# A change to a kernel

A Trainium2 kernel in raw Bass. Each change is traced through the code before it is run; then its result is given, and at the end why.

## The inputs

From the reference program:

~~~python
D_MODEL = 1024
BATCH = 1
SEQ = 512
DEPTH = 1
DEC_BATCH = 1
DEC_SEQ = 1024
PAST_LEN = 128
H_RET = 8
DK_RET = 64
DV_RET = 64
RET_CHUNK = 128
H_MLA = 4
MLA_Q_RANK = 256
MLA_KV_RANK = 128
MLA_NOPE = 128
MLA_ROPE = 64
MLA_V = 128
Q_BLOCK = 128
ROPE_BASE = 10000.0
D_MIX = H_RET * DV_RET + H_MLA * MLA_V
D_IN = 2 * H_RET * DK_RET + 2 * H_RET * DV_RET + MLA_Q_RANK + MLA_KV_RANK + MLA_ROPE
N_GROUPS = 4
EXPERTS_PER_GROUP = 8
N_EXPERTS = N_GROUPS * EXPERTS_PER_GROUP
TOP_K = 2
D_EXPERT = 512
MOE_BLOCK = 128
EPS = 1e-6
kernel_name = 'hymba_retnet_mla_hmoe_encoder'
_drawn_inputs = setup_inputs
def setup_inputs(seed: int = 0) -> dict:
    key = jax.random.key(seed)
    ks = jax.random.split(key, 20)
    f32 = jnp.float32
    nrm = lambda k, shape, scale: jax.random.normal(k, shape, f32) * scale
    base_decay = -(5.0 + jnp.arange(H_RET, dtype=f32)) * math.log(2.0)
    return {
        'x_prompt': nrm(ks[0], (BATCH, SEQ, D_MODEL), 1.0),
        'x_sample': nrm(ks[1], (DEC_BATCH, DEC_SEQ, D_MODEL), 1.0),
        'g_mix': 1.0 + nrm(ks[2], (DEPTH, D_MODEL), 0.01),
        'w_in': nrm(ks[3], (DEPTH, D_MODEL, D_IN), D_MODEL ** -0.5),
        'ret_log_decay': base_decay[None, None, :] + nrm(ks[4], (DEPTH, 2, H_RET), 0.1),
        'ret_gn_g': 1.0 + nrm(ks[5], (DEPTH, H_RET * DV_RET), 0.01),
        'mla_q_norm_g': 1.0 + nrm(ks[6], (DEPTH, MLA_Q_RANK), 0.01),
        'w_q_up': nrm(ks[7], (DEPTH, MLA_Q_RANK, H_MLA * (MLA_NOPE + MLA_ROPE)), MLA_Q_RANK ** -0.5),
        'mla_kv_norm_g': 1.0 + nrm(ks[8], (DEPTH, MLA_KV_RANK), 0.01),
        'w_kv_up': nrm(ks[9], (DEPTH, MLA_KV_RANK, H_MLA * (MLA_NOPE + MLA_V)), MLA_KV_RANK ** -0.5),
        'w_out': nrm(ks[10], (DEPTH, D_MIX, D_MODEL), D_MIX ** -0.5),
        'g_ffn': 1.0 + nrm(ks[11], (DEPTH, D_MODEL), 0.01),
        'w_router_group': nrm(ks[12], (DEPTH, D_MODEL, N_GROUPS), D_MODEL ** -0.5),
        'w_router_expert': nrm(ks[13], (DEPTH, D_MODEL, N_EXPERTS), D_MODEL ** -0.5),
        'w_exp_gate': nrm(ks[14], (DEPTH, N_EXPERTS, D_MODEL, D_EXPERT), D_MODEL ** -0.5),
        'w_exp_up': nrm(ks[15], (DEPTH, N_EXPERTS, D_MODEL, D_EXPERT), D_MODEL ** -0.5),
        'w_exp_down': nrm(ks[16], (DEPTH, N_EXPERTS, D_EXPERT, D_MODEL), D_EXPERT ** -0.5),
        'g_final': 1.0 + nrm(ks[17], (D_MODEL,), 0.01),
    }
def setup_inputs(seed=0):
    import zlib
    import numpy as np
    out = dict(_drawn_inputs(seed))
    spreads = {}
    factors = {'g_mix': 3.03,
     'ret_gn_g': 5.763,
     'mla_q_norm_g': 8.0,
     'mla_kv_norm_g': 7.256,
     'g_ffn': 3.097,
     'g_final': 5.744}
    for name, (base, spread) in spreads.items():
        noise = np.random.default_rng([zlib.crc32(name.encode()), seed]).standard_normal(out[name].shape)
        drawn = base * np.exp(spread * noise) if base else spread * noise
        out[name] = __import__('jax').numpy.asarray(drawn.astype(out[name].dtype))
    for name, factor in factors.items():
        out[name] = (out[name] * factor).astype(out[name].dtype)
    return out
~~~

## The kernel

This version passes the check below. Parts that the changes do not touch are left out, as marked.

~~~python
from contextlib import ExitStack
import numpy as np
import concourse.bass as bass
from concourse import mybir
F32 = mybir.dt.float32
F32R = mybir.dt.float32r
BF16 = mybir.dt.bfloat16
I32 = mybir.dt.int32
U32 = mybir.dt.uint32
ALU = mybir.AluOpType
ACT = mybir.ActivationFunctionType
AX = mybir.AxisListType
P = 128
D = 1024
KD = D // P
SEQS = ((0, 4), (4, 8))
TILES = 12
TOK = TILES * P
HR, DR = 8, 64
# ... lines 20 to 27 left out
class Steps:
    def __init__(self, eng, sem, per):
        self.eng, self.sem, self.per, self.base, self.n = eng, sem, per, 0, 0
    def begin(self, i):
        self.base, self.n = i * self.per, 0
    def end(self):
        assert self.n == self.per, (self.n, self.per)
    def done(self, ins):
# ... lines 36 to 43 left out
    for half in (0, 1):
        body(0, half, False)
    with eng.Fori(1, tiles // 2 - 1) as r:
        for half in (0, 1):
            body(r, half, False)
    for half in (0, 1):
        body(tiles // 2 - 1, half, half == 1)
def settle_waits(eng, tick):
    eng.sem_inc(tick, 1)
def three_passes(pe, out, st_hi, st_lo, mv_hi, mv_lo, first, last):
    pe.matmul(out, st_hi, mv_hi, start=first, stop=False)
    pe.matmul(out, st_hi, mv_lo, start=False, stop=False)
    return pe.matmul(out, st_lo, mv_hi, start=False, stop=last)
def phase_sems(nc, ctx):
    sems = []
    def clear():
# ... lines 60 to 66 left out
def phase_project(nc, x_all, w_in, g_mix, g_q, g_kv, rope, ident_d, log_decay, gn_g, dist_d, index_d, span_d, mid, mixT):
    with ExitStack() as ctx:
        def sb(name, shape, dt=F32):
            return ctx.enter_context(nc.sbuf_tensor("a_" + name, shape, dt))
        sems = phase_sems(nc, ctx)
        def sem(name):
            return phase_sem(nc, sems, "a_" + name)
        N = TILES
        NST = 6
        HW = DR // 2
        w_hi, w_lo = sb("w_hi", [P, 3, KD, 512], F32R), sb("w_lo", [P, 3, KD, 512], F32R)
        x_sb = sb("x_sb", [P, 2, D])
        xT_hi, xT_lo = sb("xT_hi", [P, 2, D], F32R), sb("xT_lo", [P, 2, D], F32R)
        late = sb("late", [P, NST, 512])
# ... lines 81 to 90 left out
        ident = sb("ident", [P, P])
# ... lines 92 to 101 left out
        gate = [late[:, i] for i in range(2)]
# ... lines 103 to 122 left out
        s_whi, s_wlo = sem("whi"), sem("wlo")
        s_x = [sem("x0"), sem("x1")]
        s_xt, s_hi, s_lo = sem("xt"), sem("hi"), sem("lo")
# ... lines 126 to 138 left out
        s_pg, s_gate, s_gate2 = sem("pg"), sem("gate"), sem("gate2")
# ... lines 140 to 144 left out
        for first, tiles in SEQS:
# ... lines 146 to 156 left out
        def _(sp):
# ... lines 158 to 163 left out
            def load_w(m):
                k, cols, _, _, raw = piece(m)
# ... lines 166 to 219 left out
        def _(pool):
            nc.gpsimd.memset(eps[:], EPS).then_inc(s_eps, 1)
            w_v = w_in.rearrange("(p k) n -> p k n", k=KD)
            for m in range(2 * KD, 5 * KD):
                k, cols, _, _, raw = piece(m)
# ... lines 225 to 248 left out
        def _(pe):
# ... lines 250 to 258 left out
            def project(g, n, out, ks):
                w = COLS[g][1]
                for k in ks:
                    if n == (0 if g in (V, K) else N):
                        pe.wait_ge(s_wlo, g * KD + k + 1)
                    rows = slice(k * P, (k + 1) * P)
# ... lines 265 to 282 left out
            def scores(t, odd):
# ... lines 284 to 292 left out
                rows = slice(odd * DR, (odd + 1) * DR)
                for pair in range(HR // 2):
                    cols = slice(pair * P, (pair + 1) * P)
# ... lines 296 to 563 left out
        def _(dve):
            def lo_of_x(n):
                for b in range(2):
                    cols = slice(b * 512, (b + 1) * 512)
# ... lines 568 to 623 left out
            def scan(t, part):
# ... lines 625 to 627 left out
                for i in due:
                    _, rows, a, b = scan_steps[i]
# ... lines 630 to 784 left out
W_QN, W_KT, W_VT, W_QR, W_CAT = 0, 1024, 1536, 2048, 2560
def phase_latent(nc, mid, w_cat, w_out, rope, ident_d, mixT, w_fold):
    SCALE = float(NOPE + ROPE) ** -0.5
    BLK = TILES // 4
    with ExitStack() as ctx:
        def sb(name, shape, dt=F32):
            return ctx.enter_context(nc.sbuf_tensor("c_" + name, shape, dt))
        sems = phase_sems(nc, ctx)
        def sem(name):
            return phase_sem(nc, sems, "c_" + name)
        ident = sb("ident", [P, P])
        angles = sb("angles", [P, TILES, 2, DR])
        work = sb("work", [P, 4096])
        w_hi, w_lo = sb("w_hi", [P, W_CAT], F32R), sb("w_lo", [P, W_CAT], F32R)
# ... lines 799 to 806 left out
        nmax, total, share = (sb(n, [P, 2]) for n in ("nmax", "total", "share"))
# ... lines 808 to 822 left out
        s_whi, s_wlo, s_ohi, s_olo = sem("whi"), sem("wlo"), sem("ohi"), sem("olo")
# ... lines 824 to 830 left out
        s_s, s_peak, s_exp, s_share, s_pn = sem("s"), sem("peak"), sem("exp"), sem("share"), sem("pn")
# ... lines 832 to 836 left out
        NU = len(units)
        halves = [SEQS[s][1] // 4 for s, _, _, _ in units]
        done = [sum(halves[:u]) for u in range(NU + 1)]
# ... lines 840 to 873 left out
        def _(pe):
# ... lines 875 to 892 left out
            def queries(b):
                pe.wait_ge(s_mlo, 2)
                cols = slice(b * 512, (b + 1) * 512)
# ... lines 896 to 904 left out
            def rotary(n):
                pe.wait_ge(s_wlo, 2)
                pe.wait_ge(s_vhi if n % 2 == 0 else s_vlo, n // 2 + 1)
                for j in range(2):
                    for k in range(2):
                        cols = slice((2 * n + j) * P, (2 * n + j + 1) * P)
# ... lines 911 to 928 left out
            def fold(h):
# ... lines 930 to 933 left out
                rows = slice(W_VT + h * P, W_VT + (h + 1) * P)
                for c in range(2):
                    cols = slice(c * 512, (c + 1) * 512)
# ... lines 937 to 961 left out
            def scores(u):
                s, h, b, j = units[u]
                first, tiles = SEQS[s]
# ... lines 965 to 988 left out
            def weigh(g):
                s, h, b = groups[g]
                first, tiles = SEQS[s]
# ... lines 992 to 1010 left out
        def _(act):
            act.wait_ge(s_w, 16)
            nc.scalar.copy(w_hi[:, 0:W_VT], w_raw[:, 0:W_VT]).then_inc(s_whi, 1)
            def split_tile(t):
                act.wait_ge(s_ct[t % 3], 16 * (t // 3 + 1))
                cols = slice(t * P, (t + 1) * P)
                x3 = stage[t % 3].rearrange("p (k i) -> p k i", k=4)
                nc.scalar.copy(cq_hi[:, :, cols], x3[:, 0:2, :])
                nc.scalar.copy(key_hi[:, :, cols], x3[:, 2:4, :]).then_inc(s_chi, 1)
# ... lines 1020 to 1023 left out
            def take_values(b):
                act.wait_ge(s_v, 2 * b + 1)
                nc.scalar.copy(v_hi[:, 4 * b:4 * b + 4, :].rearrange("p t d -> p (t d)"), po[:]).then_inc(s_vhi, 1)
# ... lines 1027 to 1042 left out
            def split_out(h):
# ... lines 1044 to 1048 left out
                nc.scalar.copy(w_hi[:, 0:1024], o_raw[h % 2]).then_inc(s_ohi, 1)
# ... lines 1050 to 1059 left out
            nc.scalar.activation(w_hi[:, W_QR:W_CAT], w_raw[:, W_QR:W_CAT], ACT.Copy, scale=SCALE).then_inc(s_whi, 1)
# ... lines 1061 to 1107 left out
            def take_hi(u):
                g, j = u // 4, u % 4
                for i, c in enumerate(banks(u)):
                    act.wait_ge(s_pt, done[u] + i + 1)
# ... lines 1112 to 1116 left out
            def take_out(g):
# ... lines 1118 to 1122 left out
                nc.scalar.copy(oT[:, g % 2, :], po[:]).then_inc(s_oev, 1)
# ... lines 1124 to 1132 left out
        def _(dve):
            nc.vector.memset(key_lo[DR:P, 1, :].bitcast(F32), 0.0).then_inc(s_zero, 1)
            dve.wait_ge(s_whi, 1)
            nc.vector.tensor_tensor(w_lo[:, 0:W_VT], w_raw[:, 0:W_VT], w_hi[:, 0:W_VT].bitcast(F32),
                                    ALU.subtract).then_inc(s_wlo, 1)
            def split_tile(t):
                dve.wait_ge(s_chi, t + 1)
                cols = slice(t * P, (t + 1) * P)
# ... lines 1141 to 1145 left out
                nc.vector.tensor_tensor(key_lo[0:DR, 1, cols], x3[0:DR, 3, :], key_hi[0:DR, 1, cols].bitcast(F32),
                                        ALU.subtract).then_inc(s_clo, 1)
            def take_m(c):
                cols = slice(c * 512, (c + 1) * 512)
                dve.wait_ge(s_mhi, c + 1)
                nc.vector.scalar_tensor_tensor(out=m_lo[:, cols], in0=pt[:, cols], scalar=SCALE,
                                               in1=m_hi[:, cols].bitcast(F32), op0=ALU.mult,
                                               op1=ALU.subtract).then_inc(s_mlo, 1)
# ... lines 1154 to 1157 left out
            def take_queries(b):
                for h in range(HM):
                    cols = slice(b * 512, (b + 1) * 512)
                    dve.wait_ge(s_qhi, HM * b + h + 1)
                    nc.vector.tensor_tensor(q_lo[:, h, cols], ps[h // 2][:, (h % 2) * 512:(h % 2 + 1) * 512],
                                            q_hi[:, h, cols].bitcast(F32), ALU.subtract).then_inc(s_qlo, 1)
# ... lines 1164 to 1180 left out
            def rot_lo(n):
                dve.wait_ge(s_rhi, n + 1)
                hi, lo = (rot[:, n % 2, :, :, a * DR:(a + 1) * DR] for a in range(2))
                nc.vector.tensor_tensor(lo, lo, hi, ALU.subtract).then_inc(s_rlo, 1)
            def split_out(h):
                dve.wait_ge(s_ohi, h + 1)
                nc.vector.tensor_tensor(w_lo[:, 0:1024], o_raw[h % 2], w_hi[:, 0:1024].bitcast(F32),
                                        ALU.subtract).then_inc(s_olo, 1)
# ... lines 1189 to 1194 left out
            nc.vector.scalar_tensor_tensor(out=w_lo[:, W_QR:W_CAT], in0=w_raw[:, W_QR:W_CAT], scalar=SCALE,
                                           in1=w_hi[:, W_QR:W_CAT].bitcast(F32), op0=ALU.mult,
                                           op1=ALU.subtract).then_inc(s_wlo, 1)
# ... lines 1198 to 1234 left out
            def normalize(u):
# ... lines 1236 to 1238 left out
                nc.vector.reciprocal(share[:, one], total[:, one]).then_inc(s_share, 1)
                dve.wait_ge(s_share, u + 1)
                if u >= 2:
                    dve.wait_ge(s_pt, done[u - 1])
                nc.vector.tensor_scalar(pn_sb[u % 2][:, 0:S], p_sb[u % 2][:, 0:S], share[:, one], None,
                                        ALU.mult).then_inc(s_pn, 1)
            def take_lo(u):
                j = u % 4
                for i, c in enumerate(banks(u)):
                    dve.wait_ge(s_phi, done[u] + i + 1)
                    nc.vector.tensor_tensor(pT3_lo[:, 4 * i:4 * i + 4, j * P:(j + 1) * P],
                                            pt[:, c * 512:(c + 1) * 512].rearrange("p (k i) -> p k i", k=4),
                                            pT3_hi[:, 4 * i:4 * i + 4, j * P:(j + 1) * P].bitcast(F32),
                                            ALU.subtract).then_inc(s_plo, 1)
# ... lines 1253 to 1261 left out
NE, NG, EPG = 32, 4, 8
FE = 512
ROWS = TILES * P
MORE = 2 * ROWS // (P + 1)
AHEAD = 5
NBLK = NE + MORE + AHEAD
NEVER = 1.0e30
NOWHERE = 1 << 20
def phase_mix(nc, mixT, x_all, w_out, w_fold, g_ffn, w_rg, w_re, ident_d, route_d, blocks_d, x_mid, h_rows, table,
              gates, blocks, n_pairs, s_tick, s_tock, raw, s_raw0, w_exp, shares):
    with ExitStack() as ctx:
        def sb(name, shape, dt=F32):
            return ctx.enter_context(nc.sbuf_tensor("d_" + name, shape, dt))
        sems = phase_sems(nc, ctx)
        def sem(name):
            return phase_sem(nc, sems, "d_" + name)
        ident = sb("ident", [P, P])
        route = sb("route", [P, 2 * NE + 2 * P])
        e_id, e_grp = route[:, 0:NE], route[:, NE:2 * NE]
        before, ones = route[:, 2 * NE:2 * NE + P], route[:, 2 * NE + P:]
        stage = sb("stage", [P, 3, D])
        w_hi, w_lo = sb("w_hi", [P, KD, D], F32R), sb("w_lo", [P, KD, D], F32R)
# ... lines 1284 to 1288 left out
        x2, h_sb, hT = sb("x2", [P, 2, D]), sb("h_sb", [P, 2, D]), sb("hT", [P, D])
# ... lines 1290 to 1308 left out
        who, gone, base = (sb(n, [P, MORE + AHEAD]) for n in ("who", "gone", "base"))
# ... lines 1310 to 1312 left out
        pp = ctx.enter_context(nc.psum_tensor("d_pp", [P, 512], F32))
        s_const, s_init, s_zero = sem("const"), sem("init"), sem("zero")
        s_raw = [sem(f"raw{i}") for i in range(3)]
        s_whi, s_wlo = sem("whi"), sem("wlo")
        s_in, s_xr = ([sem(f"{n}{i}") for i in range(2)] for n in ("in", "xr"))
        s_mhi, s_mlo, s_po, s_x2, s_sq, s_root, s_rstd, s_h = (
            sem(n) for n in ("mhi", "mlo", "po", "x2", "sq", "root", "rstd", "h"))
        s_ht, s_htev, s_r, s_rev, s_hot, s_pp, s_spot = (sem(n) for n in ("ht", "htev", "r", "rev", "hot", "pp", "spot"))
# ... lines 1321 to 1326 left out
        def _(sp):
            sp.dma_start(ident[:], ident_d).then_inc(s_const, 16)
# ... lines 1329 to 1332 left out
            sp.dma_start(blocks[:].rearrange("p a n -> p (a n)"), blocks_d).then_inc(s_const, 16)
# ... lines 1334 to 1336 left out
            for k in range(KD):
                if k >= 3:
                    sp.wait_ge(s_wlo, k - 2)
# ... lines 1340 to 1357 left out
        def _(pool):
# ... lines 1359 to 1370 left out
            pool.dma_start(table.rearrange("(p n) a -> p (n a)", p=P), empty[:]).then_inc(s_tab[1], 16)
            pool.wait_ge(s_tab[1], 16)
            def tile(r, half, last):
                t = 2 * r + half
                pool.wait_ge(s_x2, t + 1)
                settle_waits(pool, s_tick)
                pool.dma_start(x_mid[t], x2[:, half, :]).then_inc(s_keep[half], 16)
                pool.wait_ge(s_h, t + 1)
                settle_waits(pool, s_tick)
                pool.dma_start(h_rows[t], h_sb[:, half, :]).then_inc(s_keep[half], 16)
                if not (isinstance(t, int) and t == 0):
                    enter(t - 1, 1 - half)
            def enter(t, half):
                pool.wait_ge(s_spot, t + 1)
                settle_waits(pool, s_tick)
                for c in range(2):
                    pool.indirect_dma_start(out=table, out_offset=bass.IndirectOffsetOnAxis(
                        ap=spot_i[:, half, c:c + 1], axis=0), in_=entry[:, half, c, :],
                        in_offset=None).then_inc(s_tab[half], 16)
# ... lines 1390 to 1392 left out
            settle_waits(pool, s_tick)
# ... lines 1394 to 1400 left out
        def _(pe):
            pe.wait_ge(s_const, 96)
            def project(t, half):
                pe.wait_ge(s_mlo, t + 1)
                pe.wait_ge(s_x2, t - 1 if not isinstance(t, int) else max(0, t - 1))
                for b in range(2):
                    for k in range(KD):
                        if isinstance(t, int) and t == 0 and b == 0:
                            pe.wait_ge(s_wlo, k + 1)
                        rows = slice(k * P, (k + 1) * P)
# ... lines 1411 to 1415 left out
            def place_in_queue(t):
                pe.wait_ge(s_hot, t + 1)
                pe.matmul(pp[:, 0:NE], before, hot[:, 2, :], start=True, stop=False)
                pe.matmul(pp[:, 0:NE], ones, seen[:], start=False, stop=True).then_inc(s_pp, 1)
            def tile(r, half, last):
# ... lines 1421 to 1423 left out
                pe.wait_ge(s_h, t + 1)
                pe.wait_ge(s_htev, 2 * t)
                for b in range(2):
# ... lines 1427 to 1429 left out
                    ins.then_inc(s_ht, 1)
# ... lines 1431 to 1441 left out
            pe.matmul(pp[:, 0:NE], ones, seen[:], start=True, stop=True).then_inc(s_count, 1)
        @block.scalar
        def _(act):
            def split(t, r, half):
                act.wait_ge(s_in[half], 16 * (r + 1))
                act.wait_ge(s_po, t - 1 if not isinstance(t, int) else max(0, t - 1))
                nc.scalar.copy(mT_hi[:, half, :], mx[:, half, :]).then_inc(s_mhi, 1)
            split(0, 0, 0)
            for k in range(KD):
                act.wait_ge(s_raw[k % 3], 16 * (k // 3 + 1))
                nc.scalar.copy(w_hi[:, k, :], stage[:, k % 3, :]).then_inc(s_whi, 1)
            split(1, 0, 1)
            act.wait_ge(s_init, 1)
            def tile(r, half, last):
# ... lines 1456 to 1463 left out
                for b in range(2):
                    act.wait_ge(s_ht, 2 * t + b + 1)
                    act.wait_ge(s_r, t)
                    nc.scalar.copy(hT[:, b * 512:(b + 1) * 512], pt[:, b * 512:(b + 1) * 512]).then_inc(s_htev, 1)
# ... lines 1468 to 1472 left out
        def _(dve):
# ... lines 1474 to 1477 left out
            def split(t, half):
                dve.wait_ge(s_mhi, t + 1)
                nc.vector.tensor_tensor(mT_lo[:, half, :], mx[:, half, :], mT_hi[:, half, :].bitcast(F32),
                                        ALU.subtract).then_inc(s_mlo, 1)
            split(0, 0)
            for k in range(KD):
                dve.wait_ge(s_whi, k + 1)
                nc.vector.tensor_tensor(w_lo[:, k, :], stage[:, k % 3, :], w_hi[:, k, :].bitcast(F32),
                                        ALU.subtract).then_inc(s_wlo, 1)
# ... lines 1487 to 1489 left out
            def queue(t, half, again):
# ... lines 1491 to 1498 left out
                queue_steps.chain(nc.vector.scalar_tensor_tensor(out=spot[:], in0=ef[:], scalar=float(ROWS),
# ... lines 1500 to 1507 left out
            def tile(r, half, last):
# ... lines 1509 to 1517 left out
                nc.vector.scalar_tensor_tensor(out=h_sb[:, half, :], in0=x2[:, half, :], scalar=rstd[:, 0:1],
                                               in1=g_row[:], op0=ALU.mult, op1=ALU.mult).then_inc(s_h, 1)
                if not (isinstance(r, int) and r == TILES // 2 - 1):
                    split(t + 2, half)
                if not (isinstance(t, int) and t == 0):
                    queue(t - 1, 1 - half, not (isinstance(t, int) and t == 1))
# ... lines 1524 to 1526 left out
                settle_waits(dve, s_tock)
                steps.chain(nc.vector.max(g8max[:], g8[:]))
                settle_waits(dve, s_tock)
# ... lines 1530 to 1532 left out
                nc.vector.tensor_tensor(lem[:], pr[:, NG:NG + NE], mask[:], ALU.mult).then_inc(s_rev, 1)
                dve.wait_ge(s_rev, t + 1)
                steps.chain(nc.vector.tensor_scalar(pen[:], mask[:], 1.0, NEVER, ALU.subtract, ALU.mult))
                steps.chain(nc.vector.tensor_tensor(lem[:], lem[:], pen[:], ALU.add))
                settle_waits(dve, s_tock)
                steps.chain(nc.vector.max(e8[:], lem[:]))
                settle_waits(dve, s_tock)
# ... lines 1540 to 1554 left out
            nc.vector.tensor_tensor(gx[:], glog[:], gm[:].unsqueeze(2).broadcast_to([P, TILES, NG]), ALU.subtract)
            nc.vector.tensor_tensor(gd[:], elog[:, :, 1], elog[:, :, 0], ALU.subtract).then_inc(s_gexp, 1)
# ... lines 1557 to 1565 left out
            tail.chain(nc.vector.tensor_scalar(many_i[:], pp[:, 0:NE], 1.0, 1.0, ALU.max, ALU.subtract))
            tail.chain(nc.vector.tensor_scalar(many_i[:], many_i[:], 7, None, ALU.logical_shift_right))
            tail.chain(nc.vector.tensor_copy(many[:], many_i[:]))
            tail.chain(nc.vector.tensor_tensor_scan(incl[:], ones[:, 0:NE], many[:], 0.0, ALU.mult, ALU.add))
            shape = [P, MORE + AHEAD, NE]
            tail.chain(nc.vector.tensor_tensor(upto[:], incl[:].unsqueeze(1).broadcast_to(shape),
                                               step_no[:].unsqueeze(2).broadcast_to(shape), ALU.is_le))
            nc.vector.tensor_reduce(who[:], upto[:], AX.X, ALU.add)
            tail.chain(nc.vector.tensor_tensor(uses[:], upto[:], many[:].unsqueeze(1).broadcast_to(shape), ALU.mult))
            nc.vector.tensor_reduce(gone[:], uses[:], AX.X, ALU.add)
            tail.chain(nc.vector.tensor_scalar(who[:], who[:], float(NE - 1), None, ALU.min))
            tail.chain(nc.vector.tensor_tensor(base[:], step_no[:], gone[:], ALU.subtract))
            tail.chain(nc.vector.tensor_scalar(base[:], base[:], 1.0, float(P), ALU.add, ALU.mult))
            tail.chain(nc.vector.scalar_tensor_tensor(out=base[:], in0=who[:], scalar=float(ROWS), in1=base[:],
                                                      op0=ALU.mult, op1=ALU.add))
            nc.vector.tensor_copy(blocks[:, 0, NE:], who[0:1, :])
            nc.vector.tensor_scalar(blocks[:, 1, NE:], base[0:1, :], float(NE * ROWS - P), None, ALU.min)
            tail.chain(nc.vector.tensor_scalar(many_i[:, 0:1], incl[:, NE - 1:NE], float(NE + 1), None, ALU.add))
            tail.chain(nc.vector.tensor_scalar(many_i[:, 0:1], many_i[:, 0:1], 1, None, ALU.logical_shift_right))
            nc.vector.tensor_copy(n_pairs[:, 0:1], many_i[0:1, 0:1])
            tail.chain(nc.vector.tensor_scalar(n_pairs[:, 1:2], many_i[0:1, 0:1], -1.0, None, ALU.add))
def raw_span(j):
    return slice(2048 * (j % 2), 2048 * (j % 2 + 1))
def phase_experts(nc, w_exp, ident_d, h_rows, table, shares, blocks, n_pairs, s_tick, raw, s_raw, x_mid, g_final,
                  out):
    KF = FE // P
    with ExitStack() as ctx:
        def sb(name, shape, dt=F32):
            return ctx.enter_context(nc.sbuf_tensor("e_" + name, shape, dt))
        sems = phase_sems(nc, ctx)
        def sem(name):
            return phase_sem(nc, sems, "e_" + name)
# ... lines 1598 to 1610 stand in the diff
        x_sum = [raw[:, t // 4, (t % 4) * D:(t % 4 + 1) * D] for t in range(TILES)]
        junk = act_g[:].bitcast(BF16)
        pg, pu = (ctx.enter_context(nc.psum_tensor(f"e_{n}", [P, 512], F32)) for n in ("pg", "pu"))
        px = ctx.enter_context(nc.psum_tensor("e_px", [P, 1024], F32))
        ph = ctx.enter_context(nc.psum_tensor("e_ph", [P, 512], F32))
        py = ctx.enter_context(nc.psum_tensor("e_py", [P, 1024], F32))
# ... lines 1617 to 1625 stand in the diff
        s_xmid = [sem(f"xmid{j}") for j in range(6)]
        s_sq, s_root, s_rstd, s_out, s_kept = (sem(n) for n in ("sq", "root", "rstd", "out", "kept"))
        block = ctx.enter_context(nc.Block())
        span = raw_span
        def pair_count(eng):
            return eng.value_load(n_pairs[0:1, 0:1], min_val=NE // 2, max_val=(NE + MORE + 1) // 2)
        def each_block(eng, body):
            for half in range(2):
                body(0, half)
            with eng.Fori(1, pair_count(eng)) as r:
                for half in range(2):
                    body(r, half)
        @block.sync
# ... lines 1639 to 1654 stand in the diff
            for j in range(6):
                sp.dma_start(raw[:, j // 2, span(j)].rearrange("p (t n) -> p t n", t=2),
                             x_mid[2 * j:2 * j + 2].rearrange("t p n -> p t n")).then_inc(s_xmid[j], 16)
            for t in range(TILES):
                sp.wait_ge(s_out, t + 1)
                sp.dma_start(out[t], x_sum[t]).then_inc(s_kept, 16)
            sp.wait_ge(s_kept, 16 * TILES)
# ... lines 1662 to 1709 stand in the diff
            def transpose_rows(b, half):
                for j in range(4):
# ... lines 1712 to 1753 stand in the diff
        def _(act):
            def split(j, n):
                act.wait_ge(s_raw[j], 16 * (n + 1))
                free_after(act, j, n)
                nc.scalar.copy(w_hi[:, j // 2, span(j)], raw[:, j // 2, span(j)]).then_inc(s_whi[j], 1)
            def rows_hi(n):
# ... lines 1760 to 1789 stand in the diff
                act.wait_ge(s_rstd, t)
                one = slice(t, t + 1)
                nc.scalar.activation(junk, x_sum[t], ACT.Square, accum_out=ssq[:, one]).then_inc(s_sq, 1)
                act.wait_ge(s_sq, t + 1)
                nc.scalar.activation(root[:, one], ssq[:, one], ACT.Sqrt, bias=eps[:],
                                     scale=1.0 / D).then_inc(s_root, 1)
        @block.vector
        def _(dve):
            def split(j, n):
                dve.wait_ge(s_whi[j], n + 1)
                nc.vector.tensor_tensor(w_lo[:, j // 2, span(j)], raw[:, j // 2, span(j)],
                                        w_hi[:, j // 2, span(j)].bitcast(F32), ALU.subtract).then_inc(s_wlo[j], 1)
            def rows_lo(n):
                for b in range(2):
                    cols = slice(b * 512, (b + 1) * 512)
# ... lines 1805 to 1836 stand in the diff
                dve.wait_ge(s_root, t + 1)
                nc.vector.reciprocal(rstd[:, one], root[:, one]).then_inc(s_rstd, 1)
                dve.wait_ge(s_rstd, t + 1)
                nc.vector.scalar_tensor_tensor(out=x_sum[t], in0=x_sum[t], scalar=rstd[:, one], in1=g_row[:],
                                               op0=ALU.mult, op1=ALU.mult).then_inc(s_out, 1)
def tables():
# ... lines 1843 to 1849 left out
    return {
        "rope": rope.reshape(TILES, P, 2, DR).astype(np.float32),
        "ident": np.eye(P, dtype=np.float32),
# ... lines 1853 to 1856 left out
        "route": np.concatenate([np.broadcast_to(np.arange(NE), (P, NE)),
                                 np.broadcast_to(np.arange(NE) // EPG, (P, NE)),
                                 (j < i), np.ones((P, P))], 1).astype(np.float32),
        "blocks": np.concatenate([np.arange(NE), np.zeros(MORE + AHEAD), np.arange(NE) * ROWS,
                                  np.zeros(MORE + AHEAD)])[None, :].astype(np.int32),
# ... lines 1862 to 1872 left out
def build(nc, d, out):
# ... lines 1874 to 1879 left out
    h_rows = scratch("h_rows", (ROWS, D))
    shares = scratch("shares", (2 * ROWS, 1))
    table = scratch("table", (NE * ROWS, 2), I32)
    with ExitStack() as ctx:
        s_tick, s_tock = (ctx.enter_context(nc.semaphore(n)) for n in ("tick", "tock"))
        phase_project(nc, d["x"], d["w_in"], d["g_mix"], d["g_q"], d["g_kv"], d["rope"], d["ident"], d["log_decay"],
                      d["gn_g"], d["dist"], d["index"], d["spans"], mid, mixT)
        phase_latent(nc, mid, d["w_cat"], d["w_out"], d["rope"], d["ident"], mixT, w_fold)
        gates = ctx.enter_context(nc.sbuf_tensor("gates", [P, TILES, 2], F32))
        blocks = ctx.enter_context(nc.sbuf_tensor("blocks", [1, 2, NBLK], I32))
        n_pairs = ctx.enter_context(nc.sbuf_tensor("n_pairs", [1, 2], I32))
        raw = ctx.enter_context(nc.sbuf_tensor("raw", [P, 3, 4096], F32))
        s_raw = [ctx.enter_context(nc.semaphore(f"raw{j}")) for j in range(6)]
        w_exp = [d[n].rearrange("e (p k) n -> e p (k n)", p=P) for n in ("w_gate", "w_up", "w_down")]
        phase_mix(nc, mixT, d["x"], d["w_out"], w_fold, d["g_ffn"], d["w_rg"], d["w_re"], d["ident"], d["route"],
                  d["blocks"], x_mid, h_rows.rearrange("(t p) n -> t p n", p=P), table, gates, blocks, n_pairs,
                  s_tick, s_tock, raw, s_raw, w_exp, shares)
        phase_experts(nc, w_exp, d["ident"], h_rows, table, shares, blocks, n_pairs, s_tick, raw, s_raw, x_mid,
# ... lines 1898 to 1913 left out
    cut = SEQS[0][1] * P
    return y[:, :cut], y[:, cut:]
~~~

## The check

Each version is built for the chip and then run in the instruction-level simulator with its race detector on. The run must end, and the outputs must be finite and agree with the reference within bounds. A version can fail by a data race, a semaphore race, a deadlock, NaN or inf, wrong values, a read of memory that it has not written, or a refusal by the build. The simulator fills memory that was never written with NaN and refuses most reads of bytes that still belong to an earlier tile.

## Change 1, to the kernel above

~~~diff
--- before.py
+++ after.py
@@ -1598,13 +1598,12 @@
         ident = sb("ident", [P, P])
         w_hi, w_lo = sb("w_hi", [P, 3, 4096], F32R), sb("w_lo", [P, 3, 4096], F32R)
         who = [sb(f"who{i}", [P, 2], I32) for i in range(2)]
-        code = [sb(f"code{i}", [P, 1], I32) for i in range(2)]
+        code = [sb(f"code{i}", [P, 2], I32) for i in range(2)]
         xg = [sb(f"xg{i}", [P, D]) for i in range(2)]
         xT_hi, xT_lo = sb("xT_hi", [P, D], F32R), sb("xT_lo", [P, D], F32R)
         act_g, h_sb = sb("act_g", [P, FE]), sb("h_sb", [P, FE])
         hT_hi, hT_lo = sb("hT_hi", [P, FE], F32R), sb("hT_lo", [P, FE], F32R)
         y_sb = [sb(f"y_sb{i}", [P, D]) for i in range(2)]
-        part = [sb(f"part{i}", [P, 1]) for i in range(2)]
         gate = [sb(f"gate{i}", [P, 1]) for i in range(2)]
         g_row, eps = sb("g_row", [P, D]), sb("eps", [P, 1])
         ssq, root, rstd = sb("ssq", [P, TILES]), sb("root", [P, TILES]), sb("rstd", [P, TILES])
@@ -1617,9 +1616,10 @@
         s_const = sem("const")
         s_whi = [sem(f"whi{j}") for j in range(6)]
         s_wlo = [sem(f"wlo{j}") for j in range(6)]
-        s_code = sem("code")
         s_xt, s_xhi, s_xlo = sem("xt"), sem("xhi"), sem("xlo")
-        s_who, s_xg, s_store = ([sem(f"{n}{i}") for i in range(2)] for n in ("who", "xg", "store"))
+        s_who, s_xg, s_code, s_share, s_store = ([sem(f"{n}{i}") for i in range(2)]
+                                                 for n in ("who", "xg", "code", "share", "store"))
+        s_clear = sem("clear")
         s_gate, s_up, s_silu, s_h, s_ht, s_hhi, s_hlo = (sem(n) for n in ("gate", "up", "silu", "h", "ht", "hhi", "hlo"))
         s_y, s_ya, s_yd = sem("y"), sem("ya"), sem("yd")
         s_eps = sem("eps")
@@ -1639,16 +1639,24 @@
         def _(sp):
             sp.dma_start(ident[:], ident_d).then_inc(s_const, 16)
             sp.dma_start(g_row[:], g_final.partition_broadcast(P)).then_inc(s_const, 16)
-            def load(r, half):
-                n = 2 * r + half
-                if isinstance(r, int) and n == 0:
-                    return
-                e = n if isinstance(r, int) else sp.value_load(blocks[0:1, 0, bass.ds(n, 1)], min_val=0,
-                                                               max_val=NE - 1)
-                for j in range(6):
+            def load(n, e, pieces):
+                for j in pieces:
                     sp.wait_ge(s_wlo[j], n)
                     sp.dma_start(raw[:, j // 2, span(j)], w_exp[j // 2][e][:, span(j)]).then_inc(s_raw[j], 16)
-            each_block(sp, load)
+            def expert(n):
+                return n if isinstance(n, int) else sp.value_load(blocks[0:1, 0, bass.ds(n, 1)], min_val=0,
+                                                                  max_val=NE - 1)
+            def step(r, half):
+                n = 2 * r + half
+                if isinstance(r, int):
+                    if n:
+                        load(n, n, range(4))
+                else:
+                    load(n, expert(n), range(4))
+                    load(n - 1, expert(n - 1), (4, 5))
+            each_block(sp, step)
+            last = sp.value_load(n_pairs[0:1, 1:2], min_val=0, max_val=(NE + MORE + 1) // 2)
+            load(2 * last + 1, expert(2 * last + 1), (4, 5))
             pairs_done = pair_count(sp)
             for half in range(2):
                 sp.wait_ge(s_store[half], 16 * pairs_done)
@@ -1662,48 +1670,57 @@
         @block.gpsimd
         def _(pool):
             x_rows = x_mid.rearrange("t p n -> (t p) n")
-            def gather(n, r, half, base):
+            def start_of(n):
+                if isinstance(n, int):
+                    return n * ROWS
+                return pool.value_load(blocks[0:1, 1, bass.ds(n, 1)], min_val=0, max_val=NE * ROWS - P)
+            def list_rows(half, base):
                 pool.dma_start(who[half][:], table[bass.ds(base, P), :]).then_inc(s_who[half], 16)
+            def gather_rows(r, half):
                 pool.wait_ge(s_who[half], 16 * (r + 1))
-                pool.wait_ge(s_xt, 2 * n - 2 if not (isinstance(r, int) and r == 0) else 0)
                 settle_waits(pool, s_tick)
                 pool.indirect_dma_start(out=xg[half][:], out_offset=None, in_=h_rows,
                                         in_offset=bass.IndirectOffsetOnAxis(ap=who[half][:, 0:1], axis=0),
                                         bounds_check=ROWS - 1, oob_is_err=False).then_inc(s_xg[half], 16)
-                pool.indirect_dma_start(out=part[half][:], out_offset=None, in_=shares,
-                                        in_offset=bass.IndirectOffsetOnAxis(ap=who[half][:, 1:2], axis=0),
-                                        bounds_check=2 * ROWS - 1, oob_is_err=False).then_inc(s_xg[half], 16)
-            for half in range(2):
-                nc.gpsimd.memset(part[half][:], 0.0)
-                nc.gpsimd.memset(xg[half][:], 0.0).then_inc(s_code, 1)
-            pool.wait_ge(s_code, 2)
-            for half in range(2):
-                gather(half, 0, half, half * ROWS)
-            def step(r, half):
-                n = 2 * r + half
-                if isinstance(r, int):
-                    ahead = (n + 2) * ROWS
-                else:
-                    ahead = pool.value_load(blocks[0:1, 1, bass.ds(n + 2, 1)], min_val=0, max_val=NE * ROWS - P)
-                pool.wait_ge(s_xg[half], 32 * (r + 1))
-                pool.wait_ge(s_store[half], 16 * r)
+            def gather_shares(r, half):
+                pool.wait_ge(s_code[half], 16 * (r + 1))
                 settle_waits(pool, s_tick)
-                nc.gpsimd.tensor_copy(code[half][:], who[half][:, 0:1])
-                nc.gpsimd.tensor_copy(gate[half][:], part[half][:]).then_inc(s_code, 1)
-                pool.wait_ge(s_code, n + 3)
-                settle_waits(pool, s_tick)
-                gather(n + 2, r + 1, half, ahead)
+                pool.indirect_dma_start(out=gate[half][:], out_offset=None, in_=shares,
+                                        in_offset=bass.IndirectOffsetOnAxis(ap=code[half][:, 1:2], axis=0),
+                                        bounds_check=2 * ROWS - 1, oob_is_err=False).then_inc(s_share[half], 16)
+            def add_rows(n, half):
                 pool.wait_ge(s_ya, n + 1)
                 pool.wait_ge(s_yd, n + 1)
-                if half:
-                    pool.wait_ge(s_store[0], 16 * (r + 1))
-                else:
-                    pool.wait_ge(s_store[1], 16 * r)
                 settle_waits(pool, s_tick)
                 pool.indirect_dma_start(out=x_rows, out_offset=bass.IndirectOffsetOnAxis(ap=code[half][:, 0:1], axis=0),
                                         in_=y_sb[half][:], in_offset=None, bounds_check=ROWS - 1,
                                         oob_is_err=False, compute_op=ALU.add).then_inc(s_store[half], 16)
+            for half in range(2):
+                nc.gpsimd.memset(gate[half][:], 0.0)
+                nc.gpsimd.memset(xg[half][:], 0.0).then_inc(s_clear, 1)
+            pool.wait_ge(s_clear, 2)
+            for half in range(2):
+                list_rows(half, half * ROWS)
+            for half in range(2):
+                gather_rows(0, half)
+            def step(r, half):
+                n = 2 * r + half
+                pool.wait_ge(s_xg[half], 16 * (r + 1))
+                list_rows(half, start_of(n + 2))
+                pool.wait_ge(s_store[half], 16 * r)
+                settle_waits(pool, s_tick)
+                pool.dma_start(code[half][:], table[bass.ds(start_of(n), P), :]).then_inc(s_code[half], 16)
+                pool.wait_ge(s_xt, 2 * n + 2)
+                gather_rows(r + 1, half)
+                gather_shares(r, half)
+                if isinstance(r, int):
+                    if half:
+                        add_rows(0, 0)
+                else:
+                    add_rows(n - 1, 1 - half)
             each_block(pool, step)
+            last = pool.value_load(n_pairs[0:1, 1:2], min_val=0, max_val=(NE + MORE + 1) // 2)
+            add_rows(2 * last + 1, 1)
         @block.tensor
         def _(pe):
             pe.wait_ge(s_const, 32)
@@ -1712,42 +1729,54 @@
                     k = 4 * b + j
                     ins = pe.transpose(px[:, k * P:(k + 1) * P], xg[half][:, k:D:KD], ident[:])
                 ins.then_inc(s_xt, 1)
-            pe.wait_ge(s_xg[0], 32)
-            transpose_rows(0, 0)
-            transpose_rows(1, 0)
-            def step(r, half):
-                n = 2 * r + half
-                pe.wait_ge(s_xlo, 2 * (n + 1))
-                for m, (acc, done) in enumerate(((pg, s_gate), (pu, s_up))):
-                    if m == 0:
-                        pe.wait_ge(s_h, n)
-                    for k in range(KD):
-                        if k % 4 == 0:
-                            pe.wait_ge(s_wlo[2 * m + k // 4], n + 1)
-                        rows, cols = slice(k * P, (k + 1) * P), slice(k * FE, (k + 1) * FE)
-                        ins = three_passes(pe, acc[:], xT_hi[:, rows], xT_lo[:, rows], w_hi[:, m, cols],
-                                           w_lo[:, m, cols], k == 0, k == KD - 1)
-                    ins.then_inc(done, 1)
-                pe.wait_ge(s_xg[1 - half], 32 * (r + half + 1))
-                transpose_rows(0, 1 - half)
-                pe.wait_ge(s_h, n + 1)
-                pe.wait_ge(s_hlo, n)
-                for k in range(KF):
-                    ins = pe.transpose(ph[:, k * P:(k + 1) * P], h_sb[:, k:FE:KF], ident[:])
-                ins.then_inc(s_ht, 1)
-                transpose_rows(1, 1 - half)
-                pe.wait_ge(s_hlo, n + 1)
-                pe.wait_ge(s_ya, n)
-                pe.wait_ge(s_yd, n)
-                for k in range(KF):
+            def take_in(m, acc, n):
+                for k in range(KD):
+                    if k % 4 == 0:
+                        pe.wait_ge(s_wlo[2 * m + k // 4], n + 1)
+                    rows, cols = slice(k * P, (k + 1) * P), slice(k * FE, (k + 1) * FE)
+                    ins = three_passes(pe, acc[:], xT_hi[:, rows], xT_lo[:, rows], w_hi[:, m, cols],
+                                       w_lo[:, m, cols], k == 0, k == KD - 1)
+                return ins
+            def give_out(n, ks):
+                if 0 in ks:
+                    pe.wait_ge(s_hlo, n + 1)
+                    pe.wait_ge(s_ya, n)
+                    pe.wait_ge(s_yd, n)
+                for k in ks:
                     if k % 2 == 0:
                         pe.wait_ge(s_wlo[4 + k // 2], n + 1)
                     for b in range(2):
                         rows, cols = slice(k * P, (k + 1) * P), slice(k * D + b * 512, k * D + (b + 1) * 512)
                         ins = three_passes(pe, py[:, b * 512:(b + 1) * 512], hT_hi[:, rows], hT_lo[:, rows],
                                            w_hi[:, 2, cols], w_lo[:, 2, cols], k == 0, k == KF - 1)
-                ins.then_inc(s_y, 1)
+                return ins
+            def turn_hidden(n):
+                pe.wait_ge(s_h, n + 1)
+                pe.wait_ge(s_hlo, n)
+                for k in range(KF):
+                    ins = pe.transpose(ph[:, k * P:(k + 1) * P], h_sb[:, k:FE:KF], ident[:])
+                ins.then_inc(s_ht, 1)
+            pe.wait_ge(s_xg[0], 16)
+            transpose_rows(0, 0)
+            transpose_rows(1, 0)
+            def step(r, half):
+                n = 2 * r + half
+                pe.wait_ge(s_xlo, 2 * (n + 1))
+                pe.wait_ge(s_h, n)
+                take_in(0, pg, n).then_inc(s_gate, 1)
+                take_in(1, pu, n).then_inc(s_up, 1)
+                pe.wait_ge(s_xg[1 - half], 16 * (r + half + 1))
+                transpose_rows(0, 1 - half)
+                transpose_rows(1, 1 - half)
+                if isinstance(r, int) and n == 0:
+                    turn_hidden(0)
+                else:
+                    give_out(n - 1, (0, 1))
+                    turn_hidden(n)
+                    give_out(n - 1, (2, 3)).then_inc(s_y, 1)
             each_block(pe, step)
+            last = pe.value_load(n_pairs[0:1, 1:2], min_val=0, max_val=(NE + MORE + 1) // 2)
+            give_out(2 * last + 1, range(KF)).then_inc(s_y, 1)
         def free_after(eng, j, n):
             eng.wait_ge((s_gate, s_up, s_y)[j // 2], n)
         @block.scalar
@@ -1760,30 +1789,39 @@
                 for b in range(2):
                     act.wait_ge(s_xt, 2 * n + b + 1)
                     nc.scalar.copy(xT_hi[:, b * 512:(b + 1) * 512], px[:, b * 512:(b + 1) * 512]).then_inc(s_xhi, 1)
-            def take_y(n, half):
+            def take_y(n, r, half):
                 act.wait_ge(s_y, n + 1)
-                act.wait_ge(s_code, n + 3)
+                act.wait_ge(s_share[half], 16 * (r + 1))
+                act.wait_ge(s_store[half], 16 * r)
                 nc.scalar.activation(y_sb[half][:, 0:512], py[:, 0:512], ACT.Copy,
                                      scale=gate[half][:, 0:1]).then_inc(s_ya, 1)
-            rows_hi(0)
+            def late(n, first):
+                split(4, n)
+                split(5, n)
+                act.wait_ge(s_ht, n + 1)
+                if not first:
+                    act.wait_ge(s_y, n)
+                nc.scalar.copy(hT_hi[:], ph[:]).then_inc(s_hhi, 1)
             def step(r, half):
                 n = 2 * r + half
                 split(0, n)
                 split(1, n)
+                rows_hi(n)
                 split(2, n)
                 split(3, n)
-                if not (isinstance(r, int) and n == 0):
-                    take_y(n - 1, 1 - half)
+                if isinstance(r, int):
+                    if n:
+                        late(0, True)
+                else:
+                    take_y(n - 2, r - 1, half)
+                    late(n - 1, False)
                 act.wait_ge(s_gate, n + 1)
                 nc.scalar.activation(act_g[:], pg[:], ACT.Silu).then_inc(s_silu, 1)
-                split(4, n)
-                split(5, n)
-                act.wait_ge(s_ht, n + 1)
-                nc.scalar.copy(hT_hi[:], ph[:]).then_inc(s_hhi, 1)
-                rows_hi(n + 1)
             each_block(act, step)
             last = act.value_load(n_pairs[0:1, 1:2], min_val=0, max_val=(NE + MORE + 1) // 2)
-            take_y(2 * last + 1, 1)
+            take_y(2 * last, last, 0)
+            late(2 * last + 1, False)
+            take_y(2 * last + 1, last, 1)
             act.wait_ge(s_eps, 1)
             for t in range(TILES):
                 act.wait_ge(s_xmid[t // 2], 16)
@@ -1805,32 +1843,43 @@
                     dve.wait_ge(s_xhi, 2 * n + b + 1)
                     nc.vector.tensor_tensor(xT_lo[:, cols], px[:, cols], xT_hi[:, cols].bitcast(F32),
                                             ALU.subtract).then_inc(s_xlo, 1)
-            def take_y(n, half):
+            def take_y(n, r, half):
                 dve.wait_ge(s_y, n + 1)
-                dve.wait_ge(s_code, n + 3)
+                dve.wait_ge(s_share[half], 16 * (r + 1))
+                dve.wait_ge(s_store[half], 16 * r)
                 nc.vector.tensor_scalar(y_sb[half][:, 512:1024], py[:, 512:1024], gate[half][:, 0:1], None,
                                         ALU.mult).then_inc(s_yd, 1)
             nc.vector.memset(eps[:], EPS).then_inc(s_eps, 1)
-            rows_lo(0)
+            def hidden(n):
+                dve.wait_ge(s_silu, n + 1)
+                dve.wait_ge(s_up, n + 1)
+                nc.vector.tensor_tensor(h_sb[:], act_g[:], pu[:], ALU.mult).then_inc(s_h, 1)
+            def late(n):
+                dve.wait_ge(s_hhi, n + 1)
+                nc.vector.tensor_tensor(hT_lo[:], ph[:], hT_hi[:].bitcast(F32), ALU.subtract).then_inc(s_hlo, 1)
+                split(4, n)
+                split(5, n)
             def step(r, half):
                 n = 2 * r + half
                 split(0, n)
                 split(1, n)
+                if not (isinstance(r, int) and n == 0):
+                    hidden(n - 1)
+                rows_lo(n)
                 split(2, n)
                 split(3, n)
-                if not (isinstance(r, int) and n == 0):
-                    take_y(n - 1, 1 - half)
-                split(4, n)
-                dve.wait_ge(s_silu, n + 1)
-                dve.wait_ge(s_up, n + 1)
-                nc.vector.tensor_tensor(h_sb[:], act_g[:], pu[:], ALU.mult).then_inc(s_h, 1)
-                dve.wait_ge(s_hhi, n + 1)
-                nc.vector.tensor_tensor(hT_lo[:], ph[:], hT_hi[:].bitcast(F32), ALU.subtract).then_inc(s_hlo, 1)
-                split(5, n)
-                rows_lo(n + 1)
+                if isinstance(r, int):
+                    if n:
+                        late(0)
+                else:
+                    take_y(n - 2, r - 1, half)
+                    late(n - 1)
             each_block(dve, step)
             last = dve.value_load(n_pairs[0:1, 1:2], min_val=0, max_val=(NE + MORE + 1) // 2)
-            take_y(2 * last + 1, 1)
+            hidden(2 * last + 1)
+            take_y(2 * last, last, 0)
+            late(2 * last + 1)
+            take_y(2 * last + 1, last, 1)
             dve.wait_ge(s_const, 32)
             for t in range(TILES):
                 one = slice(t, t + 1)
~~~

### Trace

1. The diff, hunk by hunk.
 - Buffers: `code` grows to [P, 2]; `part` goes.
 - Semaphores: `s_code` becomes two, and `s_share` (two) and `s_clear` are added.
 - Sync: `load` takes pieces; pieces 0-3 of block n are loaded in step n, pieces 4, 5 of n-1 later in it, with a tail after the loop.
 - Pool: the gather is split into `list_rows`, `gather_rows` and `gather_shares`, and the accumulate of the old `step` becomes `add_rows`. `code` now comes by DMA from `table`, and `add_rows` runs one block late. The alternating `s_store` waits before the accumulate go.
 - PE: `give_out(n-1)` moves into step n around `turn_hidden(n)`, with a tail. Banks: pg, pu, px, ph, py.
 - ACT and DVE: `take_y` runs two blocks late; `late` and `hidden` run one block late, with tails.

2. Weight pieces. At n=1 Sync loads pieces 0-3 of block 1; at n=2 it loads 0-3 of block 2, then 4, 5 of block 1. Pieces of block 0 are not loaded here, as before. A load of piece 4 for n waits `s_wlo[4] >= n`, met by DVE `late(n-1)`, so each raw span is free. After the loop, `load(2 * last + 1, ...)` supplies the final pieces. MORE = 3072//129 = 23 and NBLK = 60; with the declared maximum 28 the index is 57, inside the table.

3. Does the shifted order deadlock? PE step n: gate and up of n, transposes of n+1, half of `give_out(n-1)`, then `turn_hidden(n)` waiting `s_h >= n+1`. That comes from DVE step n+1, after its `split(0, n+1)` and `split(1, n+1)`. Those need ACT's splits, which wait `s_gate >= n+1`, already signalled in PE step n, and raw pieces that wait `s_wlo >= n+1` from DVE step n. ACT reaches step n+1 after `late(n-1)`, which needs `s_ht >= n` and `s_y >= n-1`, both from PE step n-1. No cycle.

4. First trips. n=0: PE takes rows 0, transposes rows 1, waits `s_h >= 1`. DVE step 1 runs `hidden(0)` on `s_silu >= 1` and `s_up >= 1`. ACT step 1 then meets `late(0, True)` on `s_ht >= 1`. PE step 1 meets `give_out(0, (0, 1))` on `s_hlo >= 1`. At n=2 `take_y(0, 0, 0)` needs `s_y >= 1`, from PE step 1.
 Last trip: DVE does `hidden(2 * last + 1)` first after its loop, which frees PE's last `turn_hidden`; then `take_y(2 * last)`, `late`, and the last `take_y` follow in matching order on ACT and DVE.

5. Can xT_hi be overwritten while the up projection of n-1 reads it? ACT's `rows_hi(n)` now follows only waits on `s_gate >= n`. It also waits `s_xt >= 2n+1`, raised by a transpose issued after `take_in(1, pu, n-1)`. The Trainium skill (TensorE page) states that matmuls start and complete in program order, so that count implies the up matmuls ended. DVE's `rows_lo(n)` also follows `hidden(n-1)`, which waits `s_up >= n`.

6. PSUM. pg and pu are rewritten after `s_h >= n`. px is rewritten after `s_xlo >= 2n+2`. ph is rewritten after `s_hlo >= n`. py restarts after `s_ya` and `s_yd >= n`. The py groups stay open while ph is transposed, but py's two 2 KiB halves and ph are separate banks. ACT and DVE read different py banks. No conflict.

7. h_sb, act_g and hT. `hidden(n-1)` overwrites h_sb after DVE `late(n-2)`, whose `s_hhi` rests on `s_ht >= n-1`. Silu of n follows gate n, which follows `s_h >= n`, so act_g is free. `hT_hi` for n-1 waits `s_y >= n-1`, except at block 0, where nothing was there. w_hi piece 4 for n waits `s_y >= n`; w_lo follows through `s_whi[4]`.

8. Pool buffers. `who[half]` is reloaded after `s_xg >= 16(r+1)`, so its gather has ended. `gather_rows(r + 1, half)` waits `s_who >= 16(r+2)`; the prologue gives 16 and trips 0 to r give 16(r+1) more, which matches. xg is free by `s_xt >= 2n+2`. `code` and `gate` are reused after `s_store[half] >= 16r`; that accumulate followed `s_ya` and `s_yd`, which followed `s_share`. `y_sb` has its own `s_store` wait in both `take_y` functions. Each of Pool's DMA semaphores here has one transfer in flight. `list_rows` has no `settle_waits` after its wait, but the old prologue's wait on `s_code` was followed directly by the same DMA.

9. Are unlisted gate rows defined? `gate` is zeroed before `s_clear`, and later skipped rows keep finite shares. Their rows are out of bounds for the accumulate, so they do not reach x_rows. Column 1 of `code` is the same table column that `who[:, 1:2]` supplied.

10. Order between accumulates into x_rows. The old code waited for the previous block's store. In the loop, step n now waits `s_store[half] >= 16 * r`, covering block n-2, before issuing `add_rows(n-1)`. n=2: waits `s_store[0] >= 16`, then adds block 1. n=3: waits `s_store[1] >= 16`, then adds block 2. Ordered.

11. The tail, taking last = 15. Step 31 waits `s_store[1] >= 240` and issues `add_rows(30, 0)`. Then `add_rows(31, 1)` waits only `s_ya >= 32` and `s_yd >= 32`. ACT's `take_y(31)` waits `s_store[1] >= 240`, not `s_store[0] >= 256`. PE's `give_out(31)` waits `s_ya` and `s_yd >= 31`. Nothing carries completion of block 30's accumulate to block 31's. The DMA page of the Trainium skill says that a write landing inside an accumulate's read-to-write interval is lost, whatever the queue, so the semaphore must be awaited.

12. Do those two touch one row? With no extra blocks they are experts 30 and 31, in one group, and a token may choose both. With an odd number of extras the last block is padding, presumably with indices out of bounds. With an even number they are overflow blocks, which share rows only if a token overflowed in both. The passing `enter` issues two scatters into `table` with no wait between, so the check does not treat every pair of indirect writes to one tensor as a race; actual rows may decide. The routing counts cannot be formed here.
 In time, block 31 still needs its 24 matmuls of 512 columns and `take_y` after block 30's add is allowed. Finite values are therefore likely right even with shared rows.

13. Weighing. Deadlock, PSUM, weight reuse and counts close. The one open place is the last accumulate pair: a missing order that matters only if rows overlap and the detector compares rows in one queue. The likelier forecast is a pass, with a data race as the main alternative. The riskiest new access that closes is the early `rows_hi(n)`, closed by its `s_xt` wait behind PE order.

Verdict before the run: it passes the check (chance of passing: 60 in 100).

### Result

The version failed with a data race.

~~~text
RaceCondition: Single-core race (core 0)
READ(s_x_mid) without proper synchronization with prior op WRITE(s_x_mid) that updates e_store0 to 256, but this READ only waited on e_store0 >= 240 since its last clear or decrement (40 increments before that are not counted). Both are SDMA packets (numbered per (queue, engine) ring, over the whole run, in the order their producers registered them): prior is packet #248 on SWDGE queue 0 (qPoolDynamic) engine 1; current is packet #249 on SWDGE queue 0 (qPoolDynamic) engine 0: different SDMA engines of one queue, and nothing but a waited semaphore orders packets across engines. Remedy: wait the [cut]
Prior Instruction I-9636 :  PL DMACopy out=[dt.float32@s_x_mid_set:[[1024, 1536], [1, 1024]]] in=[dt.float32@e_y_sb0_set:[[1024, 128], [1, 1024]], dt.int32@e_code0_set:[[2, 128], [1, 1]], R[Pool_val_1535_9634]] queue=qPoolDynamic mode=Copy oob_is_err=False cce_op=AluOpType.add single_packet=False ant_dge_precooked=False  update:S[e_store0]+=16
Current Instruction I-9657 :  PL DMACopy out=[dt.float32@s_x_mid_set:[[1024, 1536], [1, 1024]]] in=[dt.float32@e_y_sb1_set:[[1024, 128], [1, 1024]], dt.int32@e_code1_set:[[2, 128], [1, 1]], R[Pool_val_1535_9655]] queue=qPoolDynamic mode=Copy oob_is_err=False cce_op=AluOpType.add single_packet=False ant_dge_precooked=False  update:S[e_store1]+=16
~~~

## Trying a fix

Step 11 found this fault. The prior write is block 30's accumulate, which brings `e_store0` to 256. The reading accumulate, block 31's, had only `e_store0 >= 240` behind it. The tail `add_rows(2 * last + 1, 1)` needs Pool's wait for `16 * (last + 1)`.

~~~diff
--- before.py
+++ after.py
@@ -1721,4 +1721,5 @@
             each_block(pool, step)
             last = pool.value_load(n_pairs[0:1, 1:2], min_val=0, max_val=(NE + MORE + 1) // 2)
+            pool.wait_ge(s_store[0], 16 * (last + 1))
             add_rows(2 * last + 1, 1)
         @block.tensor
~~~

With `last = 15` the new wait asks for 256, which block 30's accumulate supplies without needing block 31, so no deadlock arises. `settle_waits` inside `add_rows` still stands between the waits and the DMA. In the loop, `s_store[half] >= 16 * r` already orders each neighbouring pair. The remaining risk is a fault hidden behind this report, such as a race in Sync's final loads or wrong values; the counts traced there close, so a pass is likely. Chance of passing: 90 in 100.

The patched version passed the check.

The run confirms that one wait in Pool's tail is enough for this check; the patched version was not run on a chip. It cures the fault: the last accumulate now follows the completion of the one before it. Only the overlap of those two transfers is given up, and the late order of the change stays. No other printed place shows the slip.

## Why change 1 failed

The DMA page of the Trainium skill gives the rule: an accumulate reads its destination and writes later, and another accumulate's write landing between is lost. On a chip an addition could be lost where the last two blocks share a token. The 24 matmuls issued before the last add do not guarantee that the earlier one has landed. Before the change, each add waited for the other half's store; the moved adds rely on the next step's wait, which the tail lacks.

The trace in hindsight. Step 11 had the fault exactly. Steps 12 and 13 then talked it away.

Step 12 took the two scatters in `enter` as evidence that the check might let such a pair pass. Those are plain writes to distinct rows of `table`, while the last two blocks can share rows of `x_rows`. The accumulate has `compute_op=ALU.add`, so it also reads `x_rows`, and the message reports a READ after a WRITE. Step 12 also counted the 24 matmuls as protection, although elapsed time is no semaphore wait.

Its own first branch, no extra blocks, makes the last two blocks experts 30 and 31 of one group, where one token may choose both. The message agrees with that branch: sixteen pairs follow from `NE + 1` = 33 shifted right by one.

The removed `pool.wait_ge(s_store[0], 16 * (r + 1))`, printed in the diff, showed an order between neighbouring adds that the new tail had to supply itself.

To carry over. When accumulating DMAs that may touch the same rows of one tensor are moved one step late in a loop, check that the peeled last one still waits for its predecessor's completion semaphore. Neither the shared queue nor the compute time between them supplies that order.
